# A change to a kernel

A Trainium2 kernel in Tile. Each change is traced through the code before it is run; then its result is given, and at the end why.

## The inputs

From the reference program:

~~~python
D_MODEL = 1024
BATCH = 1
SEQ = 256
DEPTH = 2
RWKV_HEADS = 8
RWKV_HEAD_DIM = 64
RWKV_WIDTH = RWKV_HEADS * RWKV_HEAD_DIM
DECAY_LORA = 64
AAA_LORA = 64
GATE_LORA = 128
RWKV_GN_EPS = 64e-5
RWKV_COLS = 3 * RWKV_WIDTH + DECAY_LORA + AAA_LORA + GATE_LORA
CONF_WIDTH = 256
CONF_CONV_WIDTH = 31
CONF_COLS = 2 * CONF_WIDTH
SHORT_WIDTH = 256
SHORT_CONV_WIDTH = 3
SHORT_COLS = 3 * SHORT_WIDTH
N_BRANCHES = 3
GATE_COLS = N_BRANCHES * D_MODEL
IN_COLS = RWKV_COLS + CONF_COLS + SHORT_COLS + GATE_COLS
D_FF = 2816
N_EXPERTS = 8
TOP_K = 2
EXPERT_FF = 2816
MOE_BLOCK = 256
LN_EPS = 1e-5
kernel_name = "hybrid_rwkv7_conformer_shortconv_moe_deepnorm"
~~~

The reference program's inputs, by name, type and shape:

~~~text
x: float32 [1, 256, 1024]
w_in: float32 [2, 1024, 6144]
rwkv_mu: float32 [2, 1792]
rwkv_w0: float32 [2, 512]
rwkv_w2: float32 [2, 64, 512]
rwkv_a0: float32 [2, 512]
rwkv_a2: float32 [2, 64, 512]
rwkv_g2: float32 [2, 128, 512]
rwkv_k_k: float32 [2, 512]
rwkv_k_a: float32 [2, 512]
rwkv_r_k: float32 [2, 8, 64]
rwkv_ln_g: float32 [2, 512]
rwkv_ln_b: float32 [2, 512]
rwkv_w_o: float32 [2, 512, 1024]
conf_dw: float32 [2, 31, 256]
conf_dw_b: float32 [2, 256]
conf_ln_g: float32 [2, 256]
conf_ln_b: float32 [2, 256]
conf_w_o: float32 [2, 256, 1024]
short_dw: float32 [2, 3, 256]
short_w_o: float32 [2, 256, 1024]
w_out: float32 [2, 1024, 1024]
ln1_g: float32 [2, 1024]
ln1_b: float32 [2, 1024]
ffn_w_gate: float32 [1, 1024, 2816]
ffn_w_up: float32 [1, 1024, 2816]
ffn_w_down: float32 [1, 2816, 1024]
moe_router: float32 [1, 1024, 8]
moe_w_gate: float32 [1, 8, 1024, 2816]
moe_w_up: float32 [1, 8, 1024, 2816]
moe_w_down: float32 [1, 8, 2816, 1024]
ln2_g: float32 [2, 1024]
ln2_b: float32 [2, 1024]
~~~

## The kernel

This version passes the check below. Parts that the changes do not touch are left out, as marked.

~~~python
import math
from contextlib import ExitStack
import numpy as np
import concourse.bass as bass
import concourse.bacc as bacc
import concourse.tile as tile
from concourse import mybir
from concourse.bass_utils import run_bass_kernel_spmd
F32 = mybir.dt.float32
F32R = mybir.dt.float32r
U32 = mybir.dt.uint32
I32 = mybir.dt.int32
AF = mybir.ActivationFunctionType
OP = mybir.AluOpType
AX = mybir.AxisListType
PSUM = bass.MemoryType.PSUM
D = 1024
T = 256
DEPTH = 2
NH = 8
CH = 4
FF = 2816
NE = 8
NJ = FF // 256
ALPHA = (2.0 * DEPTH) ** 0.25
# ... lines 26 to 43 left out
def pack(inp):
# ... lines 45 to 91 left out
    wst = np.stack(units)
# ... lines 93 to 104 left out
    lnp = np.stack([np.stack([f[n + "_g"][l], f[n + "_b"][l]]) for l in range(DEPTH) for n in ("ln1", "ln2")])
    router = f["moe_router"][0].reshape(8, 128, NE).transpose(1, 0, 2)
    arr = {
        "xtok": x.reshape(2, 128, D),
        "xT": x.T.reshape(8, 128, T).transpose(1, 0, 2),
        "wst": wst, "par": par, "lora": lora, "lnp": lnp, "router": router,
    }
    return {k: np.ascontiguousarray(v) for k, v in arr.items()}
class Net:
    A_TAGS = ("a", "Pi", "QR", "XV", "r", "k", "kk", "v", "RH")
    def __init__(self, ctx, tc, A, out, dbg=None, stop=None):
        self.ctx, self.tc, self.nc, self.A, self.out = ctx, tc, tc.nc, A, out
        self.dbg, self.stop = dbg or {}, stop
        nc = tc.nc
        self.unit = 0
        self.cst = ctx.enter_context(tc.tile_pool(name="cst", bufs=1))
        self.act = ctx.enter_context(tc.tile_pool(name="act", bufs=1))
        self.ring = ctx.enter_context(tc.tile_pool(name="ring", bufs=RING))
        self.hl = ctx.enter_context(tc.tile_pool(name="hl", bufs=HL))
        self.psA = ctx.enter_context(tc.tile_pool(name="psA", bufs=3, space=PSUM))
        self.psB = ctx.enter_context(tc.tile_pool(name="psB", bufs=5, space=PSUM))
        self.rings = [(self.ring, RING)]
        self.hls = [(self.hl, HL)]
        self.nhl = 0
    def dump(self, name, ap):
        if name in self.dbg:
            self.nc.sync.dma_start(self.dbg[name], ap)
    def pa(self):
        return self.psA.tile([128, 512], F32, name="pa")
    def pb(self):
        return self.psB.tile([128, 512], F32, name="pb")
    def fetch(self):
        pool = self.pick(self.rings, self.unit)
        raw = pool.tile([128, 2048], F32, name="raw")
        self.nc.sync.dma_start(raw, self.A["wst"][self.unit])
        self.unit += 1
        return raw
    def pick(self, pools, i):
        i %= sum(n for _, n in pools)
# ... lines 144 to 147 left out
    def split(self, src):
        pool = self.pick(self.hls, self.nhl)
        self.nhl += 1
        hi = pool.tile([128, 1024], F32R, name="hi")
        self.nc.scalar.copy(hi, src)
        lo = pool.tile([128, 1024], F32R, name="lo")
        self.nc.vector.tensor_sub(lo, src, hi)
        return hi, lo
    def halves(self):
        raw = self.fetch()
        for h in range(2):
            yield self.split(raw[:, h * 1024:(h + 1) * 1024])
    def mm3(self, out, lh, ll, rh, rl, start, stop):
        mm = self.nc.tensor.matmul
        mm(out, lhsT=lh, rhs=rh, start=start, stop=False)
        mm(out, lhsT=lh, rhs=rl, start=False, stop=False)
        mm(out, lhsT=ll, rhs=rh, start=False, stop=stop)
    def stt(self, out, a, s, b, op0=OP.mult, op1=OP.add):
        self.nc.vector.scalar_tensor_tensor(out, a, s, b, op0=op0, op1=op1)
    def hilo(self, pool, src, shape, name, bufs=None):
        hi = pool.tile(shape, F32R, name=name + "h", bufs=bufs)
        lo = pool.tile(shape, F32R, name=name + "l", bufs=bufs)
        self.nc.scalar.copy(hi, src)
        self.nc.vector.tensor_sub(lo, src, hi)
        return hi, lo
    def constants(self):
        with self.tc.tile_pool(name="tmpc", bufs=1, side="right") as tp:
            self.constants_(tp)
    def constants_(self, tp):
        nc, cst, A = self.nc, self.cst, self.A
        jp = tp.tile([128, 128], I32, name="jp")
        nc.gpsimd.iota(jp, pattern=[[1, 128]], base=0, channel_multiplier=-1)
# ... lines 180 to 186 stand in the diff
        nc.gpsimd.iota(si, pattern=[[0, 1]], base=0, channel_multiplier=1)
        tf = tp.tile([128, 128], F32, name="tf")
        nc.vector.tensor_copy(tf, ti)
        pf = tp.tile([128, 1], F32, name="pf")
        nc.vector.tensor_copy(pf, si)
        half = tp.tile([128, 1], F32, name="half")
        nc.vector.tensor_scalar(half, pf, 64.0, None, op0=OP.is_ge)
        sf = tp.tile([128, 1], F32, name="sf")
        self.stt(sf, half, -64.0, pf)
        mask = cst.tile([128, 128], F32, name="mask")
        self.mask = mask
        nc.vector.tensor_scalar(mask[:, 0:64], tf[:, 0:64], sf, None, op0=OP.is_gt)
        nc.vector.tensor_scalar(mask[:, 64:128], tf[:, 0:64], sf, None, op0=OP.is_ge)
        sb = tp.tile([128, 1], F32, name="sb")
        ci = tp.tile([128, 1], I32, name="ci")
        nc.vector.tensor_single_scalar(ci, si, 4, op=OP.logical_shift_right)
        nc.vector.tensor_single_scalar(ci, ci, 3, op=OP.bitwise_and)
        nc.vector.tensor_copy(sb, ci)
        tb = tp.tile([128, 64], F32, name="tb")
        tbi = tp.tile([128, 64], I32, name="tbi")
        nc.gpsimd.iota(tbi, pattern=[[1, 4], [0, 16]], base=0, channel_multiplier=0)
        nc.vector.tensor_copy(tb, tbi)
        m1 = cst.tile([128, 64], F32, name="m1")
        m2 = cst.tile([128, 64], F32, name="m2")
        s2 = tp.tile([128, 1], F32, name="s2")
        t2 = tp.tile([128, 64], F32, name="t2")
        nc.vector.tensor_scalar(s2, sb, 2.0, None, op0=OP.is_ge)
        nc.vector.tensor_scalar(t2, tb, 2.0, None, op0=OP.is_ge)
        nc.vector.tensor_scalar(m2, t2, s2, None, op0=OP.is_gt)
        nc.vector.tensor_scalar(m1, tb, sb, None, op0=OP.is_gt)
        nc.vector.tensor_sub(m1, m1, m2)
        self.m1, self.m2 = m1, m2
        self.od = cst.tile([128, 1], F32, name="od")
        nc.vector.tensor_single_scalar(ci, si, 1, op=OP.bitwise_and)
        nc.vector.tensor_copy(self.od, ci)
        self.ev = cst.tile([128, 1], F32, name="ev")
        nc.vector.tensor_scalar(self.ev, self.od, -1.0, 1.0, op0=OP.mult, op1=OP.add)
        self.nev = cst.tile([128, 1], F32, name="nev")
        nc.vector.tensor_scalar(self.nev, self.ev, -1.0, None, op0=OP.mult)
        eyei = tp.tile([128, 256], I32, name="eyei")
        nc.gpsimd.iota(eyei, pattern=[[1, 16], [-1, 16]], base=0, channel_multiplier=0)
        self.eye = cst.tile([128, 16, 16], F32, name="eye")
        nc.vector.tensor_scalar(self.eye.rearrange("p a b -> p (a b)"), eyei, 0.0, None, op0=OP.is_equal)
        self.bd = cst.tile([128, 128], F32, name="bd")
# ... lines 231 to 233 left out
        self.bdm = cst.tile([128, 128], F32, name="bdm")
        nc.vector.tensor_scalar(self.bdm, self.bd, 1.0 / 64.0, None, op0=OP.mult)
        self.hs = cst.tile([128, 4, 8], F32, name="hs")
# ... lines 237 to 240 left out
        self.hsm = cst.tile([128, 4, 8], F32, name="hsm")
        nc.vector.tensor_scalar(self.hsm, self.hs, 1.0 / 64.0, None, op0=OP.mult)
        pt = self.pb()
        self.hsT = cst.tile([8, 4, 128], F32, name="hsT")
        for i in range(4):
            nc.tensor.transpose(pt[0:8, i * 128:(i + 1) * 128], self.hs[:, i, :], self.ident)
        nc.scalar.copy(self.hsT.rearrange("p a b -> p (a b)"), pt[0:8, :])
        self.onc = cst.tile([128, 128], F32, name="onc")
        nc.vector.memset(self.onc, 1.0 / 256.0)
        self.rst = cst.tile([128, 256], F32, name="rst")
        nc.vector.memset(self.rst, 1.0)
        nc.vector.memset(self.rst.rearrange("p (c t) -> p c t", t=64)[:, :, 0:1], 0.0)
        self.Sbd = [cst.tile([128, 4, 2, 64], F32, name=f"Sbd{i}") for i in range(2)]
        for t in self.Sbd:
            nc.vector.memset(t, 0.0)
        self.eps = cst.tile([128, 2], F32, name="eps")
        nc.vector.memset(self.eps[:, 0:1], LN_EPS)
# ... lines 258 to 267 left out
    def load_x(self):
        nc, A = self.nc, self.A
        with self.tc.tile_pool(name="xin", bufs=1) as xp:
            xf = xp.tile([128, 8, T], F32, name="xf")
            nc.scalar.dma_start(xf, A["xT"])
            self.xTh = self.act.tile([128, 8, T], F32R, name="xTh")
            self.xTl = self.act.tile([128, 8, T], F32R, name="xTl")
# ... lines 275 to 284 left out
        ps = self.pa()
        for c, hl in enumerate(self.halves()):
            self.proj(ps[:, c * 256:(c + 1) * 256], hl)
        return ps
    def mixer(self, l):
        nc, tc = self.nc, self.tc
        W, WA_ = self.rwb, self.rw
        def t4(name, dt=F32, bufs=None):
            return (WA_ if name in self.A_TAGS else W).tile([128, 4, T], dt, name=name, bufs=bufs)
        lora = self.ring.tile([128, 2048], F32, name="raw")[:, 0:1024]
        nc.sync.dma_start(lora, self.A["lora"][l])
        dst = {"r": t4("r"), "k": t4("k"), "v": t4("v")}
# ... lines 297 to 299 left out
            t = W.tile([128, T], F32, name="sh", bufs=2)
# ... lines 301 to 306 left out
        Pi = t4("Pi")
        g = t4("g")
        def lora_part():
# ... lines 310 to 313 left out
            for i in range(0, 4, 2):
# ... lines 315 to 318 left out
                for j in range(2):
                    nc.scalar.activation(a[:, i + j], ps[:, j * T:(j + 1) * T], AF.Sigmoid,
                                         bias=self.p(l, "a0", i + j))
            for i in range(0, 4, 2):
# ... lines 323 to 326 left out
                for j in range(2):
                    nc.scalar.activation(sig[:, i + j], ps[:, j * T:(j + 1) * T], AF.Sigmoid,
                                         bias=self.p(l, "w0", i + j))
# ... lines 330 to 352 left out
        kk = t4("kk")
# ... lines 354 to 357 left out
        ps = self.pb()
# ... lines 359 to 363 left out
        QR = WA_.tile([128, 4, CH, 2, 64], F32, name="QR")
        BK = [W.tile([128, 4, 2, 64], F32, name="BK", bufs=5) for _ in range(CH)]
# ... lines 366 to 368 left out
            t = W.tile([128, T], F32, name="sh", bufs=2)
# ... lines 370 to 394 left out
        XV = WA_.tile([128, CH, NH, 64], F32, name="XV")
# ... lines 396 to 412 left out
        M = W.tile([128, 2, 2, NH, 128], F32, name="M")
# ... lines 414 to 423 left out
        for c in range(CH):
# ... lines 425 to 427 left out
            BKt.append(W.tile([128, NH, 64], F32, name="BK", bufs=5))
            nc.scalar.copy(BKt[c].rearrange("p h t -> p (h t)"), ps)
        self.dump(f"M{l}", M)
        y = WA_.tile([128, 16, 32], F32, name="kk")
        for q in range(4):
            par = 1 if q < 2 else 0
            src = M[32 * q:32 * q + 32, par].rearrange("p c h t -> p (c h) t")
            src = src[:, :, 32 * (q % 2):32 * (q % 2) + 32].rearrange("p s (b t) -> p t s b", b=2)
# ... lines 436 to 440 left out
        tmp = W.tile([128, 256], F32, name="tmpT")
# ... lines 442 to 446 left out
        TT = WA_.tile([128, 16, 64], F32, name="r")
# ... lines 448 to 450 left out
        for dstT, view in ((TT, "p t s -> p t s"), (TN, "p t s -> p s t")):
            E = WA_.tile([128, 16, 2, 16], F32, name="RH")
            src = Tm if dstT is TT else Tm.rearrange("p t s -> p s t")
# ... lines 454 to 477 left out
        U = W.tile([128, 16, 64], F32, name="tmp", bufs=2)
        for b, ps in enumerate(sysmm(LT[0], TN)):
# ... lines 480 to 486 left out
        U = W.tile([128, 16, 64], F32, name="tmp", bufs=2)
        for b, ps in enumerate(sysmm(LT[1], TN)):
# ... lines 489 to 496 left out
        for c in range(CH):
# ... lines 498 to 517 left out
            if c + 1 < CH:
# ... lines 519 to 524 left out
                pv = ps[:, 0:256].rearrange("p (a t) -> p a t", a=4)
# ... lines 526 to 556 left out
        ps = self.pb()
        for i in range(4):
            nc.tensor.matmul(ps[0:8, 0:T], lhsT=self.hsm[:, i], rhs=sq[:, i], start=i == 0, stop=i == 3)
        rs = W.tile([8, T], F32, name="d2")
# ... lines 561 to 581 left out
        self.xo = []
# ... lines 583 to 586 left out
    def fill(self, l):
        nc, tc = self.nc, self.tc
        self.ybc = self.act.tile([128, 8, T], F32, name="ybc")
        yc = self.act.tile([128, 8, T], F32, name="ga")
        with tc.tile_pool(name="fl", bufs=1) as W:
            u = W.tile([128, 2, T + 30], F32, name="u")
            nc.gpsimd.memset(u[:, :, 0:30], 0.0)
            for i, pair in enumerate(PROJ_B):
                ps = self.proj2()
                sg = W.tile([128, T], F32, name="sg", bufs=2)
# ... lines 597 to 601 left out
            for i, pair in enumerate(PROJ_C):
                ps = self.proj2()
                if i < 2:
                    sg = W.tile([128, T], F32, name="sg", bufs=2)
# ... lines 606 to 612 left out
            for n in range(8):
                ps = self.proj2()
                nc.scalar.activation(self.ybc[:, n], ps[:, 0:T], AF.Sigmoid)
                nc.scalar.activation(yc[:, n], ps[:, T:2 * T], AF.Sigmoid)
            self.ysh, self.ysl = self.hilo(W, sy, [128, 2, T], "ys")
            cv = W.tile([128, 2, T], F32, name="cv")
            for i in range(2):
                nc.vector.tensor_scalar(cv[:, i], u[:, i, 0:T], self.p(l, "dw", 31 * i), self.p(l, "dw_b", i),
                                        op0=OP.mult, op1=OP.add)
                for j in range(1, 31):
                    self.stt(cv[:, i], u[:, i, j:j + T], self.p(l, "dw", 31 * i + j), cv[:, i])
            ps = self.pa()
# ... lines 625 to 630 left out
            ps = self.pa()
            for i in range(2):
                nc.tensor.matmul(ps[:, 0:T], lhsT=self.onc, rhs=sq[:, i], start=i == 0, stop=i == 1)
            rs = W.tile([128, T], F32, name="sg", bufs=2)
            nc.scalar.activation(rs, ps[:, 0:T], AF.Sqrt, bias=self.eps[:, 0:1])
            nc.vector.reciprocal(rs, rs)
            for i in range(2):
                nc.vector.tensor_mul(cv[:, i], cv[:, i], rs)
                nc.vector.tensor_scalar(cv[:, i], cv[:, i], self.p(l, "cln_g", i), self.p(l, "cln_b", i),
                                        op0=OP.mult, op1=OP.add)
            nc.scalar.activation(sq, cv, AF.Sigmoid)
            nc.vector.tensor_mul(cv, cv, sq)
            self.dump(f"cv{l}", cv)
            self.ych, self.ycl = self.hilo(W, cv, [128, 2, T], "ys")
            for o, yh, yl in ((yc, self.ysh, self.ysl), (self.ybc, self.ych, self.ycl)):
                for hn, (hi, lo) in enumerate(self.halves()):
                    for n in range(0, 4, 2):
                        ps = self.pa()
                        for j in range(2):
                            for k in range(2):
                                s = slice(((n + j) * 2 + k) * 128, ((n + j) * 2 + k + 1) * 128)
                                self.mm3(ps[:, j * T:(j + 1) * T], hi[:, s], lo[:, s], yh[:, k], yl[:, k], k == 0, k == 1)
                        r = o[:, 4 * hn + n:4 * hn + n + 2].rearrange("p a t -> p (a t)")
                        nc.vector.tensor_mul(r, r, ps)
                        if o is self.ybc:
                            r2 = yc[:, 4 * hn + n:4 * hn + n + 2].rearrange("p a t -> p (a t)")
                            nc.vector.tensor_add(r, r, r2)
        self.ga = self.act.tile([128, 8, T], F32, name="ga")
        for n in range(4):
            ps = self.proj2()
            nc.scalar.activation(self.ga[:, 2 * n:2 * n + 2].rearrange("p a t -> p (a t)"), ps, AF.Sigmoid)
    def merge(self, l):
        nc = self.nc
        mh = self.rw.tile([128, 8, T], F32R, name="QR")
        ml = self.rw.tile([128, 8, T], F32R, name="XV")
        for g in range(2):
            raw = self.fetch()
            for hn in range(2):
                hi, lo = self.split(raw[:, hn * 1024:(hn + 1) * 1024])
                n = 4 * g + 2 * hn
                ps = self.pa()
                for j in range(2):
                    for k in range(4):
                        s = slice((j * 4 + k) * 128, (j * 4 + k + 1) * 128)
                        self.mm3(ps[:, j * T:(j + 1) * T], hi[:, s], lo[:, s], self.yah[:, k], self.yal[:, k],
                                 k == 0, k == 3)
                s = slice(n, n + 2)
                t = self.rw.tile([128, 2, T], F32, name="RH")
                nc.vector.tensor_mul(t, ps.rearrange("p (a t) -> p a t", a=2), self.ga[:, s])
                nc.vector.tensor_add(t, t, self.ybc[:, s])
                nc.scalar.copy(mh[:, s], t)
                nc.vector.tensor_sub(ml[:, s], t, mh[:, s])
        self.acc = [self.pb() for _ in range(4)]
        hl = []
        for u in range(4):
# ... lines 686 to 726 stand in the diff
                k = 4 * g + j
# ... lines 728 to 743 stand in the diff
            hl2 = W.tile([128, 2, T], F32R, name="hl2", bufs=3)
            for f in range(2):
                ps = self.proj2()
                sg = W.tile([128, T], F32, name="fs", bufs=2)
                nc.scalar.activation(sg, ps[:, 0:T], AF.Silu)
                nc.vector.tensor_mul(sg, sg, ps[:, T:2 * T])
                nc.scalar.copy(hh[:, f], sg)
                nc.vector.tensor_sub(hl2[:, f], sg, hh[:, f])
            todo.append((j, hh, hl2, list(self.halves())))
            if self.acc is None:
                self.acc = [self.pb() for _ in range(4)]
            if 1 <= j < NJ - 1:
# ... lines 756 to 846 stand in the diff
            for m in range(2):
                nc.tensor.transpose(ps[:, m * 128:(m + 1) * 128], oh[:, m, i * 128:(i + 1) * 128], self.identr)
            nc.scalar.copy(oht[:, i], ps[:, 0:T])
# ... lines 850 to 888 stand in the diff
                for u in range(2):
                    raw = self.fetch()
                    for h in range(2):
                        hi, lo = self.split(raw[:, h * 1024:(h + 1) * 1024])
                        for kk in range(2):
                            k = 4 * u + 2 * h + kk
                            s = slice(kk * 512, (kk + 1) * 512)
                            self.mm3(ps, got[0][e % 2][:, k], got[1][e % 2][:, k], hi[:, s], lo[:, s], k == 0, k == 7)
                sg = W.tile([128, 256], F32, name="fs", bufs=2)
# ... lines 898 to 904 stand in the diff
                    nc.tensor.transpose(pt[:, f * 128:(f + 1) * 128], sg[:, f * 128:(f + 1) * 128], self.ident)
                hh = W.tile([128, 2, 128], F32R, name="hh", bufs=2)
                hl2 = W.tile([128, 2, 128], F32R, name="hl2", bufs=2)
                pv = pt[:, 0:256].rearrange("p (a t) -> p a t", a=2)
                nc.scalar.copy(hh, pv)
# ... lines 910 to 986 stand in the diff
        self.load_x()
# ... lines 988 to 993 stand in the diff
                self.mixer(l)
            with tc.tile_pool(name=f"ring{l}", bufs=RING2, reuse_waits="tile") as R, \
# ... lines 996 to 1034 stand in the diff
    A, feed = {}, {}
    for k, v in arrays.items():
        feed[f"in_{k}"] = v
        A[k] = nc.dram_tensor(f"in_{k}", v.shape, mybir.dt.from_np(v.dtype), kind="ExternalInput").ap()
    out = nc.dram_tensor("out_0_dram", (2, 128, D), F32, kind="ExternalOutput").ap()
    with tile.TileContext(nc) as tc:
        with ExitStack() as ctx:
            Net(ctx, tc, A, out).run()
    r = run_bass_kernel_spmd(nc, [feed], core_ids=[0])
    return r.results[0]["out_0_dram"].reshape(1, T, D)
~~~

## The check

Each version is built for the chip and then run in the instruction-level simulator with its race detector on. The run must end, and the outputs must be finite and agree with the reference within bounds. A version can fail by a data race, a semaphore race, a deadlock, NaN or inf, wrong values, a read of memory that it has not written, or a refusal by the build. The simulator fills memory that was never written with NaN and refuses most reads of bytes that still belong to an earlier tile. Tile gives a tile its slot at its first write; tiles of one tag take their slots in the order in which the code first writes them, while other ready work may be reordered; a deadlock over slots is found when the kernel is built.

## Change 1, to the kernel above

~~~diff
--- before.py
+++ after.py
@@ -180,7 +180,7 @@
         self.ident = cst.tile([128, 128], F32, name="ident")
         nc.vector.tensor_scalar(self.ident, jp, 0.0, None, op0=OP.is_equal)
         self.upper = cst.tile([128, 128], F32, name="upper")
-        nc.vector.tensor_scalar(self.upper, jp, 0.0, None, op0=OP.is_gt)
+        nc.vector.tensor_scalar(self.upper, jp, 0.0, None, op0=OP.is_ge)
         ti = tp.tile([128, 128], I32, name="ti")
         nc.gpsimd.iota(ti, pattern=[[0, 2], [1, 64]], base=0, channel_multiplier=0)
         si = tp.tile([128, 1], I32, name="si")
@@ -686,41 +686,50 @@
             hl += list(self.halves())
             for k in (2 * u, 2 * u + 1):
                 self.out_mm(mh[:, k, 0:128], ml[:, k, 0:128], hl[k], 0, k, 7)
-        for k in range(8):
-            self.out_mm(mh[:, k, 128:256], ml[:, k, 128:256], hl[k], 1, k, 7)
-    def out_mm(self, lh, ll, hl, m, k, last):
         for n in range(2):
+            for k in range(8):
+                self.out_mm(mh[:, k, 128:256], ml[:, k, 128:256], hl[k], 1, k, 7, (n,))
+    def out_mm(self, lh, ll, hl, m, k, last, ns=(0, 1)):
+        for n in ns:
             s = slice(n * 512, (n + 1) * 512)
             self.mm3(self.acc[2 * m + n], lh, ll, hl[0][:, s], hl[1][:, s], k == 0, k == last)
     def ln_rows(self, idx, pool, names=("lnG", "lnB")):
         G = pool.tile([128, D], F32, name=names[0])
         B = pool.tile([128, D], F32, name=names[1])
-        for t, j in ((G, 0), (B, 1)):
-            row = self.A["lnp"][idx, j]
-            self.nc.gpsimd.dma_start(t, bass.AP(tensor=row.tensor, offset=row.offset, ap=[[0, 128], [1, D]]))
+        self.row_load(G, idx, 0)
+        self.row_load(B, idx, 1)
         return G, B
-    def norm(self, m, src, G, B, pool):
-        nc = self.nc
+    def row_load(self, t, idx, j):
+        row = self.A["lnp"][idx, j]
+        self.nc.gpsimd.dma_start(t, bass.AP(tensor=row.tensor, offset=row.offset, ap=[[0, 128], [1, D]]))
+    def norm(self, m, src, G, B):
+        nc, cst = self.nc, self.cst
         x = self.xt[m]
+        st = cst.tile([128, 2, 6], F32, name="st", bufs=2)
         for n in range(2):
             s = slice(n * 512, (n + 1) * 512)
-            self.stt(x[:, s], self.xo[m][:, s], ALPHA, src[n])
-        st = pool.tile([128, 2, 6], F32, name="st", bufs=2)
+            if src is not None:
+                self.stt(x[:, s], self.xo[m][:, s], ALPHA, src[n])
+            nc.vector.bn_stats(st[:, n], x[:, s])
+        mv = cst.tile([128, 2], F32, name="mv", bufs=2)
+        nc.vector.bn_aggr(mv, st)
+        rs = cst.tile([128, 1], F32, name="rs", bufs=2)
+        nc.scalar.activation(rs, mv[:, 1:2], AF.Sqrt, bias=self.eps[:, 0:1])
         for n in range(2):
-            nc.vector.bn_stats(st[:, n], x[:, n * 512:(n + 1) * 512])
-        mv = pool.tile([128, 2], F32, name="mv", bufs=2)
-        nc.vector.bn_aggr(mv, st)
-        rs = pool.tile([128, 1], F32, name="rs", bufs=2)
-        nc.scalar.activation(rs, mv[:, 1:2], AF.Sqrt, bias=self.eps[:, 0:1])
+            s = slice(n * 512, (n + 1) * 512)
+            self.stt(x[:, s], x[:, s], mv[:, 0:1], G[:, s], OP.subtract, OP.mult)
         nc.vector.reciprocal(rs, rs)
-        nc.vector.tensor_scalar(x, x, mv[:, 0:1], rs, op0=OP.subtract, op1=OP.mult)
-        nc.vector.tensor_mul(x, x, G)
-        nc.vector.tensor_add(x, x, B)
-    def to_T(self, m):
+        for n in range(2):
+            s = slice(n * 512, (n + 1) * 512)
+            self.stt(x[:, s], x[:, s], rs, B[:, s])
+    def to_T(self, m, dst=None):
         nc = self.nc
-        if m == 0:
-            self.xTh = self.act.tile([128, 8, T], F32R, name="xTh")
-            self.xTl = self.act.tile([128, 8, T], F32R, name="xTl")
+        if dst is None:
+            if m == 0:
+                self.xTh = self.act.tile([128, 8, T], F32R, name="xTh")
+                self.xTl = self.act.tile([128, 8, T], F32R, name="xTl")
+            c = slice(m * 128, (m + 1) * 128)
+            dst = self.xTh[:, :, c], self.xTl[:, :, c]
         for g in range(2):
             ps = self.pa()
             for j in range(4):
@@ -728,16 +737,15 @@
                 nc.tensor.transpose(ps[:, j * 128:(j + 1) * 128], self.xt[m][:, k * 128:(k + 1) * 128], self.ident)
             pv = ps.rearrange("p (a t) -> p a t", a=4)
             s = slice(4 * g, 4 * g + 4)
-            c = slice(m * 128, (m + 1) * 128)
-            nc.scalar.copy(self.xTh[:, s, c], pv)
-            nc.vector.tensor_sub(self.xTl[:, s, c], pv, self.xTh[:, s, c])
+            nc.scalar.copy(dst[0][:, s], pv)
+            nc.vector.tensor_sub(dst[1][:, s], pv, dst[0][:, s])
     def ffn(self, l, W):
         nc = self.nc
         self.acc = None
-        def down(m, j, hh, hl2, wd):
+        def down(m, j, hh, hl2, wd, ns=(0, 1)):
             for f in range(2):
                 s = slice(m * 128, (m + 1) * 128)
-                self.out_mm(hh[:, f, s], hl2[:, f, s], wd[f], m, 2 * j + f, 2 * NJ - 1)
+                self.out_mm(hh[:, f, s], hl2[:, f, s], wd[f], m, 2 * j + f, 2 * NJ - 1, ns)
         todo = []
         for j in range(NJ):
             hh = W.tile([128, 2, T], F32R, name="hh", bufs=3)
@@ -756,91 +764,102 @@
                 for m in range(2):
                     down(m, *todo[0])
                 todo.pop(0)
-        for m in range(2):
+        for t in todo:
+            down(0, *t)
+        for n in range(2):
             for t in todo:
-                down(m, *t)
-    def router(self, W):
-        nc = self.nc
-        tf = W.tile([128, 8, NE], F32, name="rt")
+                down(1, *t, (n,))
+    def route_consts(self):
+        nc, C = self.nc, self.cst
+        tf = C.tile([128, 8, NE], F32, name="rt")
         nc.gpsimd.dma_start(tf, self.A["router"])
-        rh, rl = self.hilo(W, tf, [128, 8, NE], "rt")
-        io8i = W.tile([128, NE], I32, name="io8i")
-        nc.gpsimd.iota(io8i, pattern=[[1, NE]], base=0, channel_multiplier=0)
-        io8 = W.tile([128, NE], F32, name="io8")
-        nc.vector.tensor_copy(io8, io8i)
-        sel = W.tile([128, 2, NE], F32, name="sel")
-        wt = self.wt = W.tile([128, 2, NE], F32, name="wt")
-        for m in range(2):
-            c = slice(m * 128, (m + 1) * 128)
-            ps = self.pa()
-            for k in range(8):
-                self.mm3(ps[:, 0:NE], self.xTh[:, k, c], self.xTl[:, k, c], rh[:, k], rl[:, k], k == 0, k == 7)
-            lg = W.tile([128, NE], F32, name="lg", bufs=2)
-            nc.vector.tensor_copy(lg, ps[:, 0:NE])
-            top = W.tile([128, 8], F32, name="top", bufs=2)
-            nc.vector.max(top, lg)
-            idx = W.tile([128, 8], U32, name="idx", bufs=2)
-            nc.vector.max_index(idx, top, lg)
-            xf = W.tile([128, 2], F32, name="idxf", bufs=2)
-            nc.vector.tensor_copy(xf, idx[:, 0:2])
-            ex = W.tile([128, 4], F32, name="ex", bufs=2)
-            nc.vector.tensor_scalar(ex[:, 0:2], top[:, 0:2], top[:, 0:1], None, op0=OP.subtract)
-            nc.scalar.activation(ex[:, 0:2], ex[:, 0:2], AF.Exp)
-            nc.vector.tensor_add(ex[:, 2:3], ex[:, 0:1], ex[:, 1:2])
-            nc.vector.reciprocal(ex[:, 2:3], ex[:, 2:3])
-            nc.vector.tensor_scalar(ex[:, 0:2], ex[:, 0:2], ex[:, 2:3], None, op0=OP.mult)
-            oh = W.tile([128, 2, NE], F32, name="oh", bufs=2)
-            for j in range(2):
-                nc.vector.tensor_scalar(oh[:, j], io8, xf[:, j:j + 1], None, op0=OP.is_equal)
-            nc.vector.tensor_add(sel[:, m], oh[:, 0], oh[:, 1])
-            nc.vector.tensor_scalar(wt[:, m], oh[:, 0], ex[:, 0:1], None, op0=OP.mult)
-            self.stt(wt[:, m], oh[:, 1], ex[:, 1:2], wt[:, m])
-        ones = W.tile([128, 128], F32, name="ones")
-        nc.vector.memset(ones, 1.0)
-        pos = self.pos = W.tile([128, 2, NE], F32, name="pos")
-        for m in range(2):
-            ps = self.pa()
-            if m:
-                nc.tensor.matmul(ps[:, 0:NE], lhsT=ones, rhs=sel[:, 0], start=True, stop=False)
-            nc.tensor.matmul(ps[:, 0:NE], lhsT=self.upper, rhs=sel[:, m], start=m == 0, stop=True)
-            nc.vector.tensor_scalar(pos[:, m], ps[:, 0:NE], 1.0, None, op0=OP.add)
-        nc.vector.tensor_mul(pos, pos, sel)
-        nc.vector.tensor_scalar(pos, pos, -1.0, None, op0=OP.add)
+        self.rt = C.tile([128, 8, 2, NE], F32R, name="rthl")
+        nc.scalar.copy(self.rt[:, :, 0], tf)
+        nc.vector.tensor_sub(self.rt[:, :, 1], tf, self.rt[:, :, 0])
+        it = C.tile([128, 128], I32, name="it")
+        nc.gpsimd.iota(it, pattern=[[1, 128]], base=0, channel_multiplier=0)
+        self.io8 = C.tile([128, NE], F32, name="io8")
+        nc.vector.tensor_copy(self.io8, it[:, 0:NE])
+        self.slot = C.tile([128, 128], F32, name="slot")
+        nc.vector.tensor_scalar(self.slot, it, 1.0, None, op0=OP.add)
+        self.ones = C.tile([128, 128], F32, name="ones")
+        nc.vector.memset(self.ones, 1.0)
+        self.identr = C.tile([128, 128], F32R, name="identr")
+        nc.vector.tensor_copy(self.identr, self.ident)
+        self.sel = C.tile([128, 2, NE], F32, name="sel")
+        self.pos = C.tile([128, 2, NE], F32, name="pos")
+        self.wt = C.tile([128, 2, NE], F32, name="wt")
+        self.top = C.tile([128, 2, 8], F32, name="top")
+        self.oh8 = C.tile([128, 2, 2, NE], F32, name="oh8")
+        self.lg = C.tile([128, 2, NE], F32, name="lg")
+        self.xkh = self.xkl = None
+    def route(self, m, xh, xl):
+        nc, C = self.nc, self.cst
+        ps = self.pa()
+        for k in range(8):
+            r = self.rt[:, k].rearrange("p a e -> p (a e)")
+            nc.tensor.matmul(ps[:, 0:2 * NE], lhsT=xh[:, k], rhs=r, start=k == 0, stop=False)
+            nc.tensor.matmul(ps[:, 0:2 * NE], lhsT=xl[:, k], rhs=r, start=False, stop=k == 7)
+        nc.vector.tensor_reduce(self.lg[:, m], ps[:, 0:2 * NE].rearrange("p (a e) -> p e a", a=2), axis=AX.X, op=OP.add)
+        nc.vector.max(self.top[:, m], self.lg[:, m])
+        idx = C.tile([128, 8], U32, name="idx", bufs=2)
+        nc.vector.max_index(idx, self.top[:, m], self.lg[:, m])
+        xf = C.tile([128, 2], F32, name="idxf", bufs=2)
+        nc.vector.tensor_copy(xf, idx[:, 0:2])
+        for j in range(2):
+            nc.vector.tensor_scalar(self.oh8[:, m, j], self.io8, xf[:, j:j + 1], None, op0=OP.is_equal)
+        nc.vector.tensor_add(self.sel[:, m], self.oh8[:, m, 0], self.oh8[:, m, 1])
+        ps = self.pa()
+        if m:
+            nc.tensor.matmul(ps[:, 0:NE], lhsT=self.ones, rhs=self.sel[:, 0], start=True, stop=False)
+        nc.tensor.matmul(ps[:, 0:NE], lhsT=self.upper, rhs=self.sel[:, m], start=m == 0, stop=True)
+        nc.vector.tensor_mul(self.pos[:, m], ps[:, 0:NE], self.sel[:, m])
+    def weights(self):
+        nc, C = self.nc, self.cst
         ps = self.pa()
         for m in range(2):
-            nc.tensor.matmul(ps[:, 0:NE], lhsT=ones, rhs=sel[:, m], start=m == 0, stop=m == 1)
-        most = W.tile([128, 1], F32, name="most")
+            nc.tensor.matmul(ps[:, 0:NE], lhsT=self.ones, rhs=self.sel[:, m], start=m == 0, stop=m == 1)
+        most = C.tile([128, 1], F32, name="most")
         nc.vector.tensor_reduce(most, ps[:, 0:NE], axis=AX.X, op=OP.max)
-        self.most = W.tile([128, 1], I32, name="mosti")
+        self.most = C.tile([128, 1], I32, name="mosti")
         nc.vector.tensor_copy(self.most, most)
-        slot = self.slot = W.tile([128, 128], F32, name="slot")
-        sli = W.tile([128, 128], I32, name="sli")
-        nc.gpsimd.iota(sli, pattern=[[1, 128]], base=0, channel_multiplier=0)
-        nc.vector.tensor_copy(slot, sli)
-        self.identr = W.tile([128, 128], F32R, name="identr")
-        nc.vector.tensor_copy(self.identr, self.ident)
-        self.dump("pos", pos)
-        self.dump("wt", wt)
+        ex = C.tile([128, 2, 2], F32, name="ex")
+        for m in range(2):
+            nc.vector.tensor_scalar(ex[:, m], self.top[:, m, 0:2], self.top[:, m, 0:1], None, op0=OP.subtract)
+        nc.scalar.activation(ex, ex, AF.Exp)
+        den = C.tile([128, 2], F32, name="den")
+        nc.vector.tensor_add(den, ex[:, :, 0], ex[:, :, 1])
+        nc.vector.reciprocal(den, den)
+        for m in range(2):
+            nc.vector.tensor_scalar(ex[:, m], ex[:, m], den[:, m:m + 1], None, op0=OP.mult)
+            nc.vector.tensor_scalar(self.wt[:, m], self.oh8[:, m, 0], ex[:, m, 0:1], None, op0=OP.mult)
+            self.stt(self.wt[:, m], self.oh8[:, m, 1], ex[:, m, 1:2], self.wt[:, m])
+        self.dump("pos", self.pos)
+        self.dump("wt", self.wt)
     def gather(self, es, W):
         nc = self.nc
         n = len(es)
         oh = W.tile([128, 2, n * 128], F32R, name="ohm", bufs=2)
-        for i, e in enumerate(es):
-            for m in range(2):
+        for m in range(2):
+            for i, e in enumerate(es):
                 nc.vector.tensor_scalar(oh[:, m, i * 128:(i + 1) * 128], self.slot, self.pos[:, m, e:e + 1], None,
                                         op0=OP.is_equal)
         xeh = [W.tile([128, 8, 128], F32R, name="xeh", bufs=3) for _ in es]
         xel = [W.tile([128, 8, 128], F32R, name="xel", bufs=3) for _ in es]
-        for k in range(8):
+        for kp in range(4):
             ps = self.pa()
-            for m in range(2):
+            for kk in range(2):
+                k = 2 * kp + kk
                 s = slice(k * 128, (k + 1) * 128)
-                nc.tensor.matmul(ps[:, 0:n * 128], lhsT=self.xkh[:, m, s], rhs=oh[:, m], start=m == 0, stop=False)
-                nc.tensor.matmul(ps[:, 0:n * 128], lhsT=self.xkl[:, m, s], rhs=oh[:, m], start=False, stop=m == 1)
+                o = ps[:, kk * 256:kk * 256 + n * 128]
+                for m in range(2):
+                    nc.tensor.matmul(o, lhsT=self.xkh[:, m, s], rhs=oh[:, m], start=m == 0, stop=False)
+                    nc.tensor.matmul(o, lhsT=self.xkl[:, m, s], rhs=oh[:, m], start=False, stop=m == 1)
+            pv = ps.rearrange("p (k i t) -> p k i t", k=2, t=128)
             for i in range(n):
-                r = ps[:, i * 128:(i + 1) * 128]
-                nc.scalar.copy(xeh[i][:, k], r)
-                nc.vector.tensor_sub(xel[i][:, k], r, xeh[i][:, k])
+                q = slice(2 * kp, 2 * kp + 2)
+                nc.scalar.copy(xeh[i][:, q], pv[:, :, i])
+                nc.vector.tensor_sub(xel[i][:, q], pv[:, :, i], xeh[i][:, q])
         oht = W.tile([128, n, T], F32R, name="oht", bufs=2)
         for i in range(n):
             ps = self.psA.tile([128, 512], F32R, name="pa")
@@ -850,39 +869,36 @@
         return xeh, xel, oht
     def moe(self, W):
         nc = self.nc
-        self.xkh = self.act.tile([128, 2, D], F32R, name="xTh")
-        self.xkl = self.act.tile([128, 2, D], F32R, name="xTl")
-        for m in range(2):
-            nc.scalar.copy(self.xkh[:, m], self.xt[m])
-            nc.vector.tensor_sub(self.xkl[:, m], self.xt[m], self.xkh[:, m])
-        acc = self.act.tile([128, 2, D], F32, name="ybc")
-        nc.gpsimd.memset(acc, 0.0)
-        self.macc = acc
+        acc = self.macc
         got = None
         pend = None
-        def down(j, hh, hl2, wd, Y):
+        def down(j, hh, hl2, wd, Y, ns=(0, 1)):
             for f in range(2):
-                for n in range(2):
+                for n in ns:
                     s = slice(n * 512, (n + 1) * 512)
                     self.mm3(Y[n], hh[:, f], hl2[:, f], wd[f][0][:, s], wd[f][1][:, s], j == 0 and f == 0,
                              j == NJ - 1 and f == 1)
-        def scatter(e, Y, oht):
-            yh = W.tile([128, D], F32R, name="yh", bufs=1)
-            yl = W.tile([128, D], F32R, name="yl", bufs=1)
-            for n in range(2):
+        def scatter(e, Y, oht, ns=(0, 1)):
+            for n in ns:
                 s = slice(n * 512, (n + 1) * 512)
-                nc.scalar.copy(yh[:, s], Y[n])
-                nc.vector.tensor_sub(yl[:, s], Y[n], yh[:, s])
-            for m in range(2):
-                for n in range(2):
-                    s = slice(n * 512, (n + 1) * 512)
+                yh = W.tile([128, 512], F32R, name="yh", bufs=2)
+                yl = W.tile([128, 512], F32R, name="yl", bufs=2)
+                nc.scalar.copy(yh, Y[n])
+                nc.vector.tensor_sub(yl, Y[n], yh)
+                for m in range(2):
                     ps = self.pb()
-                    nc.tensor.matmul(ps, lhsT=oht[:, m * 128:(m + 1) * 128], rhs=yh[:, s], start=True, stop=False)
-                    nc.tensor.matmul(ps, lhsT=oht[:, m * 128:(m + 1) * 128], rhs=yl[:, s], start=False, stop=True)
+                    nc.tensor.matmul(ps, lhsT=oht[:, m * 128:(m + 1) * 128], rhs=yh, start=True, stop=False)
+                    nc.tensor.matmul(ps, lhsT=oht[:, m * 128:(m + 1) * 128], rhs=yl, start=False, stop=True)
                     self.stt(acc[:, m, s], ps, self.wt[:, m, e:e + 1], acc[:, m, s])
         for e in range(NE):
             if e % 2 == 0:
                 got = self.gather((e, e + 1), W)
+            if e == 0:
+                self.weights()
+                for m in range(2):
+                    nc.scalar.mul(acc[:, m], self.xt[m], ALPHA)
+            if e == NE // 2:
+                self.spill(W)
             Y = None
             for j in range(NJ):
                 ps = self.pa()
@@ -898,7 +914,8 @@
                 nc.scalar.activation(sg, ps[:, 0:256], AF.Silu)
                 nc.vector.tensor_mul(sg, sg, ps[:, 256:512])
                 wd = list(self.halves())
-                if pend is not None:
+                last = e == NE - 1 and j == NJ - 1
+                if pend is not None and not last:
                     pend()
                 pt = self.pb()
                 for f in range(2):
@@ -910,77 +927,74 @@
                 nc.vector.tensor_sub(hl2, pv, hh)
                 if Y is None:
                     Y = [self.pb(), self.pb()]
-                def pend(j=j, hh=hh, hl2=hl2, wd=wd, Y=Y, e=e, oht=got[2][:, e % 2]):
-                    down(j, hh, hl2, wd, Y)
+                before = pend
+                def pend(ns=(0, 1), j=j, hh=hh, hl2=hl2, wd=wd, Y=Y, e=e, oht=got[2][:, e % 2]):
+                    down(j, hh, hl2, wd, Y, ns)
                     if j == NJ - 1:
-                        scatter(e, Y, oht)
-        pend()
-    def spill(self):
-        nc, tc = self.nc, self.tc
+                        scatter(e, Y, oht, ns)
+        for n in range(2):
+            before((n,))
+            pend((n,))
+    def spill(self, W):
+        nc, tc, K = self.nc, self.tc, self.cst
         most = nc.values_load(self.most[0:1, 0:1], min_val=0, max_val=T)
-        base = self.unit - 3 * NJ * NE
+        base = self.unit - 3 * NJ * (NE // 2)
         wst = self.A["wst"]
+        pos = K.tile([128, 2, NE], F32, name="spos")
+        wt = K.tile([128, 2, NE], F32, name="swt")
+        tmp = K.tile([128, 2, NE - 1], F32, name="rot")
+        oh = W.tile([128, 2, 128], F32R, name="ohm", bufs=2)
+        xe = W.tile([128, 8, 128], F32, name="xeh", bufs=3)
+        oht = W.tile([128, T], F32, name="oht", bufs=2)
+        ya = W.tile([128, D], F32, name="xel", bufs=3)
+        raw = [self.ring.tile([128, 2048], F32, name="raw") for _ in range(3)]
+        sg = W.tile([128, 256], F32, name="fs", bufs=2)
+        h = W.tile([128, 2, 128], F32, name="hh", bufs=2)
+        ps, pt = self.pa(), self.pb()
+        pr = self.psA.tile([128, 512], F32R, name="pa")
         with tc.If(most > 128):
-            with tc.tile_pool(name="sp", bufs=1) as W:
-                pos = W.tile([128, 2, NE], F32, name="pos")
-                wt = W.tile([128, 2, NE], F32, name="wt")
-                nc.vector.tensor_scalar(pos, self.pos, -128.0, None, op0=OP.add)
-                nc.vector.tensor_copy(wt, self.wt)
-                with tc.For_i(0, NE, 1) as e:
-                    oh = W.tile([128, 2, 128], F32, name="oh")
-                    xe = W.tile([128, 8, 128], F32, name="xe")
-                    oht = W.tile([128, T], F32, name="oht")
-                    ya = W.tile([128, D], F32, name="ya")
-                    nc.vector.memset(ya, 0.0)
+            nc.vector.tensor_scalar(pos, self.pos, -128.0, None, op0=OP.add)
+            nc.vector.tensor_copy(wt, self.wt)
+            with tc.For_i(0, NE, 1) as e:
+                nc.vector.memset(ya, 0.0)
+                for m in range(2):
+                    nc.vector.tensor_scalar(oh[:, m], self.slot, pos[:, m, 0:1], None, op0=OP.is_equal)
+                for k in range(8):
                     for m in range(2):
-                        nc.vector.tensor_scalar(oh[:, m], self.slot, pos[:, m, 0:1], None, op0=OP.is_equal)
+                        s = slice(k * 128, (k + 1) * 128)
+                        nc.tensor.matmul(ps[:, 0:128], lhsT=self.xkh[:, m, s], rhs=oh[:, m], start=m == 0, stop=False)
+                        nc.tensor.matmul(ps[:, 0:128], lhsT=self.xkl[:, m, s], rhs=oh[:, m], start=False, stop=m == 1)
+                    nc.scalar.copy(xe[:, k], ps[:, 0:128])
+                for m in range(2):
+                    nc.tensor.transpose(pr[:, m * 128:(m + 1) * 128], oh[:, m], self.identr)
+                nc.scalar.copy(oht, pr[:, 0:T])
+                for j in range(NJ):
+                    for u in range(3):
+                        src = wst[bass.ds(e * (3 * NJ) + (base + 3 * j + u), 1)]
+                        nc.sync.dma_start(raw[u], src.rearrange("a p c -> p (a c)"))
                     for k in range(8):
-                        ps = self.pa()
-                        for m in range(2):
-                            nc.tensor.matmul(ps[:, 0:128], lhsT=self.xo[m][:, k * 128:(k + 1) * 128], rhs=oh[:, m],
-                                             start=m == 0, stop=m == 1)
-                        nc.scalar.copy(xe[:, k], ps[:, 0:128])
-                    ps = self.pa()
-                    for m in range(2):
-                        nc.tensor.transpose(ps[:, m * 128:(m + 1) * 128], oh[:, m], self.ident)
-                    nc.scalar.copy(oht, ps[:, 0:T])
-                    for j in range(NJ):
-                        ps = self.pa()
-                        raw = []
-                        for u in range(3):
-                            r = W.tile([128, 2048], F32, name="sraw", bufs=3)
-                            src = wst[bass.ds(e * (3 * NJ) + (base + 3 * j + u), 1)]
-                            nc.sync.dma_start(r, src.rearrange("a p c -> p (a c)"))
-                            raw.append(r)
-                        for k in range(8):
-                            u, kk = divmod(k, 4)
-                            nc.tensor.matmul(ps, lhsT=xe[:, k], rhs=raw[u][:, kk * 512:(kk + 1) * 512],
-                                             start=k == 0, stop=k == 7)
-                        sg = W.tile([128, 256], F32, name="sfs")
-                        nc.scalar.activation(sg, ps[:, 0:256], AF.Silu)
-                        nc.vector.tensor_mul(sg, sg, ps[:, 256:512])
-                        pt = self.pb()
+                        u, kk = divmod(k, 4)
+                        nc.tensor.matmul(ps, lhsT=xe[:, k], rhs=raw[u][:, kk * 512:(kk + 1) * 512],
+                                         start=k == 0, stop=k == 7)
+                    nc.scalar.activation(sg, ps[:, 0:256], AF.Silu)
+                    nc.vector.tensor_mul(sg, sg, ps[:, 256:512])
+                    for f in range(2):
+                        nc.tensor.transpose(pt[:, f * 128:(f + 1) * 128], sg[:, f * 128:(f + 1) * 128], self.ident)
+                    nc.scalar.copy(h.rearrange("p f t -> p (f t)"), pt[:, 0:256])
+                    for n in range(2):
                         for f in range(2):
-                            nc.tensor.transpose(pt[:, f * 128:(f + 1) * 128], sg[:, f * 128:(f + 1) * 128], self.ident)
-                        h = W.tile([128, 2, 128], F32, name="sh")
-                        nc.scalar.copy(h.rearrange("p f t -> p (f t)"), pt[:, 0:256])
-                        for n in range(2):
-                            pt = self.pb()
-                            for f in range(2):
-                                nc.tensor.matmul(pt, lhsT=h[:, f],
-                                                 rhs=raw[2][:, f * 1024 + n * 512:f * 1024 + (n + 1) * 512],
-                                                 start=f == 0, stop=f == 1)
-                            nc.vector.tensor_add(ya[:, n * 512:(n + 1) * 512], pt, ya[:, n * 512:(n + 1) * 512])
-                    for m in range(2):
-                        for n in range(2):
-                            s = slice(n * 512, (n + 1) * 512)
-                            ps = self.pb()
-                            nc.tensor.matmul(ps, lhsT=oht[:, m * 128:(m + 1) * 128], rhs=ya[:, s], start=True, stop=True)
-                            self.stt(self.macc[:, m, s], ps, wt[:, m, 0:1], self.macc[:, m, s])
-                    for t in (pos, wt):
-                        tmp = W.tile([128, 2, NE - 1], F32, name="rot")
-                        nc.vector.tensor_copy(tmp, t[:, :, 1:NE])
-                        nc.vector.tensor_copy(t[:, :, 0:NE - 1], tmp)
+                            nc.tensor.matmul(pt, lhsT=h[:, f],
+                                             rhs=raw[2][:, f * 1024 + n * 512:f * 1024 + (n + 1) * 512],
+                                             start=f == 0, stop=f == 1)
+                        nc.vector.tensor_add(ya[:, n * 512:(n + 1) * 512], pt, ya[:, n * 512:(n + 1) * 512])
+                for m in range(2):
+                    for n in range(2):
+                        s = slice(n * 512, (n + 1) * 512)
+                        nc.tensor.matmul(pt, lhsT=oht[:, m * 128:(m + 1) * 128], rhs=ya[:, s], start=True, stop=True)
+                        self.stt(self.macc[:, m, s], pt, wt[:, m, 0:1], self.macc[:, m, s])
+                for t in (pos, wt):
+                    nc.vector.tensor_copy(tmp, t[:, :, 1:NE])
+                    nc.vector.tensor_copy(t[:, :, 0:NE - 1], tmp)
     def run(self):
         nc, tc = self.nc, self.tc
         self.constants()
@@ -988,6 +1002,7 @@
         dram = self.ctx.enter_context(tc.tile_pool(name="dram", bufs=1, space=bass.MemoryType.DRAM))
         self.xsave = dram.tile([2, 128, D], F32, name="xsave")
         for l in range(DEPTH):
+            moe = l % 2
             rw = ExitStack()
             self.rw = W = rw.enter_context(tc.tile_pool(name=f"rw{l}", bufs=1, side="right", reuse_waits="tile"))
             with tc.tile_pool(name=f"rwb{l}", bufs=1, reuse_waits="tile") as self.rwb:
@@ -996,39 +1011,52 @@
                     tc.tile_pool(name=f"hl{l}", bufs=HL2, reuse_waits="tile") as H:
                 self.rings.append((R, RING2))
                 self.hls.append((H, HL2))
+                if moe:
+                    self.route_consts()
                 self.merge(l)
                 G, B = self.ln_rows(2 * l, W, ("kk", "v"))
                 x = self.act.tile([128, 2, D], F32, name="ga")
                 self.xt = [x[:, m] for m in range(2)]
+                if moe:
+                    self.macc = self.act.tile([128, 2, D], F32, name="ybc")
+                    kh, kl = [self.act.tile([128, 2, D], F32R, name=n) for n in ("xTh", "xTl")]
                 for m in range(2):
-                    self.norm(m, [self.acc[2 * m], self.acc[2 * m + 1]], G, B, W)
-                    self.to_T(m)
+                    self.norm(m, [self.acc[2 * m], self.acc[2 * m + 1]], G, B)
+                    if not moe:
+                        self.to_T(m)
+                    else:
+                        xT = [W.tile([128, 8, 128], F32R, name=n) for n in (("a", "Pi"), ("r", "k"))[m]]
+                        self.to_T(m, xT)
+                        nc.scalar.copy(kh[:, m], self.xt[m])
+                        nc.vector.tensor_sub(kl[:, m], self.xt[m], kh[:, m])
+                        self.route(m, *xT)
                 self.dump(f"x1{l}0", self.xt[0])
                 rw.close()
                 self.xo = self.xt
-                K = self.ctx.enter_context(tc.tile_pool(name="keep", bufs=1, side="right", reuse_waits="tile")) if l % 2 else None
                 with tc.tile_pool(name=f"ffn{l}", bufs=1, side="right", reuse_waits="tile") as W:
-                    if l % 2 == 0:
+                    if not moe:
+                        G, B = self.ln_rows(2 * l + 1, W)
                         self.ffn(l, W)
                         src = [[self.acc[2 * m], self.acc[2 * m + 1]] for m in range(2)]
+                        for m in range(2):
+                            self.norm(m, src[m], G, B)
+                            self.to_T(m)
+                            nc.gpsimd.dma_start(self.xsave[m], self.xt[m])
                     else:
-                        self.router(K)
+                        self.xkh, self.xkl = kh, kl
                         self.moe(W)
-                        src = [[self.macc[:, m, 0:512], self.macc[:, m, 512:1024]] for m in range(2)]
+                        gb = self.act.tile([128, 2, D], F32, name="ga")
+                        self.row_load(gb[:, 0], 2 * l + 1, 0)
+                        self.row_load(gb[:, 1], 2 * l + 1, 1)
+                        self.xt = [self.macc[:, m] for m in range(2)]
+                        for m in range(2):
+                            self.norm(m, None, gb[:, 0], gb[:, 1])
+                            for n, q in enumerate((nc.sync, nc.scalar)):
+                                s = slice(n * 512, (n + 1) * 512)
+                                q.dma_start(self.out[m][:, s], self.xt[m][:, s])
+                    self.dump(f"x2{l}0", self.xt[0])
                 self.rings.pop()
                 self.hls.pop()
-            if l % 2:
-                self.spill()
-            with tc.tile_pool(name=f"ln{l}", bufs=1, side="right", reuse_waits="tile") as W:
-                G, B = self.ln_rows(2 * l + 1, W)
-                for m in range(2):
-                    self.norm(m, src[m], G, B, W)
-                    if l + 1 < DEPTH:
-                        self.to_T(m)
-                        nc.gpsimd.dma_start(self.xsave[m], self.xt[m])
-                    else:
-                        nc.sync.dma_start(self.out[m], self.xt[m])
-                self.dump(f"x2{l}0", self.xt[0])
 def kernel(**inputs):
     arrays = pack(inputs)
     nc = bacc.Bacc("TRN2", target_bir_lowering=False, num_devices=1)
~~~

### Trace

1. Hunks in order.
 - `upper` turns from `is_gt` to `is_ge`.
 - `merge`, `out_mm` and `down` get an `ns` argument, so the last accumulations run by column half into acc banks.
 - `norm` fuses G and rs, puts `st`, `mv`, `rs` in `cst`, and accepts `src=None`.
 - `to_T` takes a destination.
 - `router` splits into `route_consts`, `route` and `weights`, all in `cst`.
 - `gather` packs two k per psA bank.
 - `moe` seeds `acc` with ALPHA*x; `scatter` works by halves (`yh`, `yl`, bufs=2); the tail interleaves `before` and `pend`.
 - `spill(W)` moves inside the expert loop at e=4 and takes tiles of tags ohm, xeh, oht, xel, fs, hh, raw, pa and pb.
 - `run` moves the norms, reuses rw tags a, Pi, r, k, and drops pools `keep` and `ln`; `spill` drops pool `sp`.

2. Positions. `jp` is column minus partition, so `upper[p,c]` is 1 for c>=p and the matmul gives an inclusive count. For the first selected token that is 1, and multiplying by `sel` leaves 0 for unselected ones. `slot` is `it`+1 = 1..128. Rank 1 matches slot 1, rank 128 matches slot 128, and 0 matches nothing. For m=1, `ones` times `sel[:, 0]` is added first. In the spill, rank 129 minus 128 is 1. The three edits agree.

3. `norm`: (x-mean)*G, then *rs + B, equals the old result. For layer 1's second norm, x is `macc`, seeded by `nc.scalar.mul(acc[:, m], self.xt[m], ALPHA)` before the first scatter, so `src=None` misses no residual.

4. `merge` halves: for m=1, n=0 runs k=0..7, then n=1 runs k=0..7. Each acc is its own bank and sees `k == 0` first and `k == 7` last. In `ffn`, the remaining `todo` entries go in j order for each half. Correct sums.

5. `route`: `rt[:, k]` flattens to 16 columns, hi then lo. Two matmuls per k give xh and xl against both; the reduce over `a` yields 8 logits. `sel[:, 0]` is written in route(0) before route(1) reads it. `top` and `oh8` for both m exist before `weights`, which runs at e=0, before any scatter reads `wt`. `most` is written there too, before e=4.

6. `gather`: kk=0 writes columns 0..255 and kk=1 writes 256..511 of one bank. Does the second `start` damage the first? The Trainium skill's PSUM page says `first_mm` clears bits and not data. The first group is complete by then, so its sums stay. `pv[:, :, i]` is [128,2,128], matching `xeh[i][:, q]`.

7. Act tags: `x` in "ga" follows the old `ga`, read only in merge. `kh` and `kl` follow xTh and xTl, whose readers were the projections. `gb` takes "ga" after `x` was last read in the seed. xT in a, Pi, r, k: which of these hold `xo` stands in left-out lines. For m=1, `norm(1)` has already read `xo[1]` before "r" and "k" are written.

8. Tail: at e=7, j=10 `last` holds, so j=9's closure stays in `before` and is run first for each n. hh needs two slots, of which there are two. Y halves start at e=7 j=0 and stop at j=10, in order.

9. Now the slots in `spill(W)` at e=4. The loop body order is `got = self.gather((4, 5), W)`, then `self.spill(W)`, then at j=0 the gate projection, and only then `pend()`. What is `pend` at that point? It is the closure from e=3, j=10, with `oht=got[2][:, 1]` of pair (2,3). Since j == NJ-1 it calls `scatter(3, ...)`, which reads that oht in its matmuls.

10. Count tag "oht", `bufs=2`. Tile 0 is pair (0,1), tile 1 pair (2,3), tile 2 pair (4,5), tile 3 the spill's `oht = W.tile([128, T], F32, name="oht", bufs=2)`. Tile 0 is released by scatter(1), which ran at e=2 j=0, so tile 2 gets its slot. Tile 2 stays live until scatter(5), at e=6. Tile 1 stays live until scatter(3), which the code issues after the spill. Tile 3 is first written by `nc.scalar.copy(oht, pr[:, 0:T])` inside the If. Neither slot is free there.

11. Could scatter(3) be moved ahead of the If, as other ready work may be? Its matmuls write `ps = self.pb()`, tiles of tag "pb". The spill's `pt` is also tag "pb" and is first written inside the If, before scatter's tiles in code order. First writes within a tag keep code order, so scatter(3)'s ps cannot be written before the If's `pt`. The If is scheduled as one unit, so it cannot be half done with scatter put in between. Hence: If waits for tile 1's release, tile 1's release waits for scatter(3)'s matmuls, and these wait for `pt` in the If. A closed cycle. It depends on no input, since the build traces the If whatever `most` is.

12. The other spill tags. ohm: pair (2,3)'s is released after its gather, so one is free. xeh and xel: pair (4,5) holds two of three; pair (2,3)'s gate readers at e=3 were already issued, so the third frees. hh: the pending closure holds one of two, the other is free. fs is free. pb: Y of e=3 holds two of five. psA: `ps` and `pr` take two of three. raw needs three from `self.ring`; RING is left out. Only oht lacks a slot.

13. Spill arithmetic: `base = self.unit - 3 * NJ * (NE // 2)` subtracts 132 units after four experts, giving the first expert's unit. `macc` holds the seed and part of the scatters by then; additions commute. No fault in values.

14. Space: `cst` gains a few KiB and the ffn pool of layer 0 gains 8 KiB for lnG and lnB, against pools dropped; the total cannot be formed because ring sizes are left out.

15. Weighing: the numerics trace as sound. The certain fault on every schedule is the third live tile on the two-slot tag "oht" at e=4, with its release behind the If. The forecast is a deadlock over slots, found while the kernel is built. A refusal for space is the lesser possibility.

Verdict before the run: it deadlocks (chance of passing: 7 in 100).

### Result

The version deadlocked.

~~~text
DeadlockException: Deadlock detected!
Tile oht_11481 (needed by I-11491, BassTileConditionalBlock from kernel.py::955) is waiting for a slot of tag 'oht' (without tag= or offset=, a tile's tag is its name) of pool 'ffn1' (bufs=2); all of that tag's slots are held by oht_11453, oht_9637.
Tile raw_12064 (needed by I-12065, InstDMACopy from kernel.py::139) is waiting for a slot of tag 'raw' (without tag= or offset=, a tile's tag is its name) of pool 'ring1' (bufs=2); all of that tag's slots are held by raw_11932, raw_11957.
If the tiles on a line above must be live at the same time, raise bufs= for their tag or give some of them another tag.
  line 1068, in kernel: with tile.TileContext(nc) as tc:
~~~

## Trying a fix

Steps 10 and 11 found this: oht_11481 is the spill's tile, needed by the If I-11491 in pool 'ffn1', and oht_11453 and oht_9637 are the two holders. The line on raw_12064 shows a later fetch in 'ring1', likely only queued behind the If.

~~~diff
--- before.py
+++ after.py
@@ -946,5 +946,5 @@
         oh = W.tile([128, 2, 128], F32R, name="ohm", bufs=2)
         xe = W.tile([128, 8, 128], F32, name="xeh", bufs=3)
-        oht = W.tile([128, T], F32, name="oht", bufs=2)
+        oht = W.tile([128, T], F32, name="yh", bufs=2)
         ya = W.tile([128, D], F32, name="xel", bufs=3)
         raw = [self.ring.tile([128, 2048], F32, name="raw") for _ in range(3)]
~~~

The spill's 1 KiB tile fits a 2 KiB slot of "yh", whose earlier tiles end with scatter(2), and scatter(3) takes its own after the If. Tag "oht" then holds only pairs (2,3) and (4,5), and no space is added. The main risk is hidden: the spill wants three "raw" slots of `self.ring`, whose size stands in a left-out line, and the moved loop has not yet been run. Chance of passing: 76 in 100.

The patched version passed the check.

The pass confirms that the third claim on tag "oht" was the block, and that the three "raw" tiles of `self.ring` could be had; that the 'ring1' line was only queued was a guess, which the pass supports. The patch cures the fault without extra space, untried on a chip. It gives up an overlap: scatter(3)'s first `yh` write now follows the If's. Giving tag "oht" `bufs=3` would take 2 KiB more, which the pools of this kernel do not leave free.

## Why change 1 failed

The rule that decides is the one stated with the check: tiles of one tag are first written in the order of the code, so the If's tile comes before those that scatter(3) takes of a shared tag. With it goes the rule that an If is scheduled as one unit. In the starting kernel the spill ran after the last `pend()`, with its own `oht` in pool "sp".

On a chip. The build stops while the instructions are being ordered, so no program exists and nothing reaches a chip.

The trace in hindsight. Steps 9 to 11 decided it and hold. The message and the pass bear out the count of step 10; the "pb" link of step 11 is not named in the message and remains likely. Step 1 is wrong in one detail that decides nothing: `merge` gets no `ns` argument, it passes one to `out_mm`. Step 12's "Only oht lacks a slot" rested in part on the left-out RING; the pass of the patched version, which changed one tag name, bears it out. Step 7 on the homes of `xo` and step 14 on space rested on left-out lines too, and for these inputs and this build the pass leaves no fault there.

To carry over. When a conditional block is moved into a software-pipelined loop and takes tiles from the loop's tags, count the live tiles of each tag with the deferred closure's included. Then check whether the closure's releases can precede the block, given the first-write order of every tag they share and the data that both of them touch.
